# A change to a kernel

A Trainium2 kernel in raw Bass. Each change is traced through the code before it is run; then its result is given, and at the end why.

## The inputs

From the reference program:

~~~python
D_MODEL = 1024
BATCH = 1
SEQ = 512
DEPTH = 2
GRID_W = 64
CTX_LEN = 256
N_MIXERS = 2
N_SSD_LAYERS = (DEPTH + N_MIXERS - 1) // N_MIXERS
N_ATTN_LAYERS = DEPTH // N_MIXERS
EPS = 1e-6
SSD_EXPAND = 2
D_INNER = SSD_EXPAND * D_MODEL
SSD_HEADDIM = 64
SSD_HEADS = D_INNER // SSD_HEADDIM
SSD_GROUPS = 8
SSD_HPG = SSD_HEADS // SSD_GROUPS
D_STATE = 128
CONV_W = 5
SSD_CHUNK = 128
CONV_DIM = D_INNER + 2 * SSD_GROUPS * D_STATE
SSD_IN_DIM = 2 * D_INNER + 2 * SSD_GROUPS * D_STATE + 2 * SSD_HEADS
HEAD_DIM = 64
N_Q_HEADS = D_MODEL // HEAD_DIM
N_KV_HEADS = 4
Q_PER_KV = N_Q_HEADS // N_KV_HEADS
D_ATTN = N_Q_HEADS * HEAD_DIM
QKV_DIM = (N_Q_HEADS + 2 * N_KV_HEADS) * HEAD_DIM
ROPE_AXIS_DIM = HEAD_DIM // 2
ROPE_THETA = 10000.0
Q_BLOCK = 128
N_EXPERTS = 16
D_EXPERT = D_MODEL
EC_CAPACITY = 2
DEPTH_2 = 1
CHUNK = 64
N_MEM = 256
BRANCH_WIDTH = 512
N_BRANCH = 3
LRU_WIDTH = BRANCH_WIDTH
LRU_BLOCKS = 8
LRU_BLOCK = LRU_WIDTH // LRU_BLOCKS
CONV_WIDTH = 4
LRU_C = 8.0
def setup_inputs(seed=0):
    out = dict(first_inputs(seed))
    for name, value in second_inputs(seed + 1).items():
        if name != "x":
            out[name + "_2"] = value
    return out
def setup_inputs(seed=0):
    import zlib
    import numpy as np
    out = dict(_drawn_inputs(seed))
    spreads = {}
    factors = {'attn_q_norm_w': 8.0,
     'attn_k_norm_w': 8.0,
     'lru_b_a_2': 22.642,
     'lru_b_x_2': 8.0,
     'pool_scale_2': 4.909,
     'b_gate_2': 8.0,
     'g_mix_post_2': 3.454,
     'g_mem_pre_2': 4.44,
     'g_mem_kv_2': 2.959,
     'g_mem_post_2': 13.894,
     'g_ffn_pre_2': 11.422,
     'g_ffn_post_2': 22.021}
    for name, (base, spread) in spreads.items():
        noise = np.random.default_rng([zlib.crc32(name.encode()), seed]).standard_normal(out[name].shape)
        drawn = base * np.exp(spread * noise) if base else spread * noise
        out[name] = __import__('jax').numpy.asarray(drawn.astype(out[name].dtype))
    for name, factor in factors.items():
        out[name] = (out[name] * factor).astype(out[name].dtype)
    return out
~~~

## The kernel

This version passes the check below. Parts that the changes do not touch are left out, as marked.

~~~python
from contextlib import ExitStack
import numpy as np
import concourse.bass as bass
from concourse import mybir
F32 = mybir.dt.float32
F32R = mybir.dt.float32r
BF16 = mybir.dt.bfloat16
ALU = mybir.AluOpType
ACT = mybir.ActivationFunctionType
AX = mybir.AxisListType
P = 128
D = 1024
KD = D // P
LAT, CTX = 512, 256
NL, NC = LAT // P, CTX // P
NT = NL + NC
TOK = LAT + CTX
EPS = 1e-6
HALF = 512
DI = 2048
H = 32
HD = 64
# ... lines 23 to 28 left out
PADW = LATP + CTX + 2 * PADL
# ... lines 30 to 35 left out
SLOTS = 3
# ... lines 37 to 49 left out
class Ring:
# ... lines 51 to 58 left out
        self.ends = []
        self.hi, self.lo = env.hi, env.lo
        self.low_p, self.high_s = env.cut_sems
        self.act, self.highs = env.nc.scalar, 0
# ... lines 63 to 66 left out
        first, before = len(self.ends), self.marks
# ... lines 68 to 72 left out
        before, blocks_before, out = self.marks, self.blocks_p, []
# ... lines 74 to 85 left out
        k, ks, cols, _ = blocks[m]
# ... lines 87 to 95 left out
        k, ks, cols, _ = blocks[m]
# ... lines 97 to 108 left out
    def cut_rest(self, pool, blocks, views):
        for m in range(len(blocks)):
            self.highs += 1
            pool.wait_ge(self.high_s, self.highs)
# ... lines 113 to 116 left out
    def load_to(self, sp, end):
        while self.loaded < min(end, self.limit):
            k = self.loaded
            if k >= SLOTS:
                for sem, count in self.ends[k - SLOTS]:
                    sp.wait_ge(sem, count)
            src = self.plan[k]
            sp.dma_start(self.view(k, src.shape[1], src.shape[2]), src).then_inc(self.landed[k % SLOTS], 16)
            self.loaded += 1
    def wait(self, pe, k):
        pe.wait_ge(self.landed[k % SLOTS], 16 * (k // SLOTS + 1))
# ... lines 128 to 147 left out
        self.env = env
# ... lines 149 to 173 left out
        def _(pool):
            pool.sem_clear(range(other[0], other[-1] + 1))
# ... lines 176 to 187 left out
def carve_r(env, name, at, shape, dtype=F32R):
# ... lines 189 to 223 left out
        block = st.block()
        ps = env.ps
        @block.sync
        def _(sp):
            env.ring_.load_to(sp, 1)
            for i, s in enumerate(env.xin):
                sp.dma_start(env.x0[:, i, :], s).then_inc(env.x0_in, 16)
            env.ring_.load_to(sp, SLOTS)
# ... lines 232 to 257 left out
        def _(pe):
            pe.wait_ge(masks, 2)
            pe.wait_ge(loaded, 16 * (len(pieces) + 1))
            for t in range(tiles):
                pe.transpose(ps[:, t, 0:P], rows[:, t, :], env.ident[:]).then_inc(turned, 1)
        @block.vector
        def _(dve):
            for t in range(tiles):
                dve.wait_ge(turned, t + 1)
                dve.tensor_copy(env.cols[:, t * P:(t + 1) * P], ps[:, t, 0:P]).then_inc(copied, 1)
        @block.scalar
        def _(act):
            act.wait_ge(masks, 1)
            for src, t, r, k in pieces:
                act.dma_start(rows[r:r + k, t, :], src).then_inc(loaded, 16)
            act.dma_start(env.dtb[:], ins["ssd_dt_bias"].rearrange("a b c -> a (b c)")
                          .partition_broadcast(P)).then_inc(loaded, 16)
            act.wait_ge(loaded, 16 * (len(pieces) + 1))
            act.wait_ge(copied, 1)
            for v in range(2):
                act.activation(env.cond[:, :, v], env.cols[:, 8 * v:8 * v + 8], ACT.Silu)
def col(env, name, i=0):
    a = env.col_at[name] + i
    return env.cols[:, a:a + 1]
class Modulate:
    def __init__(self, env, st, chunks, banks, keep=()):
        self.env, self.chunks, self.banks, self.keep = env, chunks, banks, keep
# ... lines 285 to 296 left out
    def place(self, i):
# ... lines 298 to 311 left out
    def products(self, pe, i, k):
        env, bank = self.env, self.banks[0]
# ... lines 314 to 317 left out
        env.ring_.wait(pe, k)
# ... lines 319 to 347 left out
        env, (layer, c) = self.env, self.chunks[i]
# ... lines 349 to 359 left out
    def store(self, sp):
        for i, (layer, c) in enumerate(self.chunks):
            if c // 2 in self.keep:
                sp.wait_ge(self.added, i + 1)
                sp.dma_start(self.env.mod_dram[layer, :, c * HALF:(c + 1) * HALF], self.rows[:, self.place(i)]).then_inc(self.stored, 16)
    def kept(self, sp):
        sp.wait_ge(self.stored, 16 * sum(c // 2 in self.keep for _, c in self.chunks))
def prologue(env, base, hT):
# ... lines 368 to 371 left out
    with Stage(env, base) as st:
# ... lines 373 to 377 left out
        scaled, turned, out, high, low = (st.sem("rows_scaled"), st.sem("turned"), st.sem("features_out"), st.sem("high_parts"),
                                          st.sem("low_parts"))
        at = [mod.end(i) for i in range(mod.n)]
        block = st.block()
        @block.sync
        def _(sp):
            mod.start(sp)
            ring.load_to(sp, len(ring.ends) + SLOTS)
        @block.gpsimd
        def _(pool):
            mod.prepare(pool)
            for n, (o, m, u, k) in enumerate(groups):
                pool.wait_ge(out, n + 1)
                pool.tensor_copy(hh[:, k, o:o + m], whole[:, n % 4, 0:m]).then_inc(high, 1)
# ... lines 392 to 409 left out
        def _(act):
            for i in range(NT):
                act.wait_ge(env.x0_in, 16 * NT)
                act.drain()
                act.activation(junk, x[:, i, :], ACT.Square, scale=float(D) ** -0.5, accum_out=ss[:, i:i + 1]).then_inc(squared, 1)
# ... lines 415 to 419 left out
            for i in range(NT):
                act.activation(x[:, i, :], x[:, i, :], ACT.Copy, scale=rstd[:, i:i + 1]).then_inc(scaled, 1)
# ... lines 422 to 424 left out
            for n, (o, m, u, k) in enumerate(groups):
                act.wait_ge(turned, n + 1)
                if n >= 4:
                    act.wait_ge(low, n - 3)
                act.activation(whole[:, n % 4, 0:m], ps[:, n % 4, 0:m], ACT.Identity, scale=mc(1, u, k), bias=mc(0, u, k)).then_inc(out, 1)
        @block.vector
        def _(dve):
            dve.wait_ge(squared, NT)
            dve.tensor_scalar(ss, ss, EPS, None, ALU.add).then_inc(eps_in, 1)
            dve.wait_ge(rooted, 1)
            dve.reciprocal(rstd, rstd).then_inc(inverse, 1)
            for i in range(mod.n):
                mod.add(dve, i)
                mod.file(dve, i)
            for n, (o, m, u, k) in enumerate(groups):
                dve.wait_ge(high, n + 1)
                dve.tensor_tensor(hl[:, k, o:o + m], whole[:, n % 4, 0:m], hh[:, k, o:o + m], ALU.subtract).then_inc(low, 1)
def products(pe, out, x, y, start, stop):
    if not isinstance(x, tuple):
        return pe.matmul(out, x, y, start=start, stop=stop)
    for n, (a, b) in enumerate(((x[0], y[0]), (x[0], y[1]), (x[1], y[0]))):
        mm = pe.matmul(out, a, b, start=start and n == 0, stop=stop and n == 2)
    return mm
def norm_turn(env, base, src, hT, groups, width=D, token_out=None, load=None, keep=None, ssd=False):
# ... lines 449 to 452 left out
    with Stage(env, base) as st:
# ... lines 454 to 472 left out
        block = st.block()
# ... lines 474 to 492 left out
        def _(pool):
            if ssd:
                pool.wait_ge(d_in, 16)
                for i in range(nt):
                    pool.wait_ge(xt_in[i % 2], 16 * (i // 2 + 1))
                    v = xb[:, i % 2, :].rearrange("p (h e) -> p h e", e=HD)
                    pool.tensor_tensor(v, v, dsk.unsqueeze(2).broadcast_to([P, H, HD]), ALU.mult).then_inc(dx, 1)
        @block.scalar
        def _(act):
            for i in range(nt + 2):
# ... lines 503 to 513 left out
                if ssd and i >= 2:
                    act.wait_ge(inverse, i - 1)
                    act.activation(xn[:, i - 2, :], src[:, t0 + i - 2, :], ACT.Copy, scale=rstd[:, i - 2:i - 1]).then_inc(scaled, 1)
            n = 0
            for gi, (_, m, sc, sh) in enumerate(groups):
                for k in range(kd):
                    if parts:
# ... lines 521 to 523 left out
                        act.activation(whole[:, n % 2, 0:m * P], ps[:, n % 8, 0:m * P], ACT.Identity,
                                       scale=sc(k), bias=sh(k) if sh else 0.0).then_inc(out[n % 2], 1)
                    elif k % 2 == 1:
                        act.wait_ge(turned, n + 1)
                        o = groups[gi][0] * P
                        act.activation(hT[:, k, o:o + m * P], ps[:, n % 8, 0:m * P], ACT.Identity,
                                       scale=sc(k), bias=sh(k) if sh else 0.0).then_inc(out[1], 1)
# ... lines 531 to 599 left out
def ssd_project(env, t, base):
# ... lines 601 to 603 left out
    with Stage(env, base) as st:
# ... lines 605 to 635 left out
        block = st.block()
# ... lines 637 to 724 left out
        def _(pool):
            mod.prepare(pool)
            ring.cut(pool, blocks, views)
# ... lines 728 to 766 left out
        def _(dve):
# ... lines 768 to 793 left out
            width = PADW - 4
            for f in range(ft):
# ... lines 796 to 806 left out
                for j in range(1, TAPS):
                    dve.drain()
                    last = dve.scalar_tensor_tensor(c, pad[:, f % 2, j:j + width], col(env, "ssd_conv_w", j * 32 + f), c,
# ... lines 810 to 813 left out
def ssd_scan(env, t, base):
# ... lines 815 to 817 left out
    with Stage(env, base) as st:
# ... lines 819 to 836 left out
        block = st.block()
        steps = []
# ... lines 839 to 842 left out
        def _(sp):
            env.ring_.load_to(sp, len(env.ring_.ends) + SLOTS)
            v = lambda x, m: x[:, m % 2, :].rearrange("p (g c) -> p g c", g=G)
            for m, (d, i, c) in enumerate(steps):
                if m >= 2:
                    sp.wait_ge(st_s, (m - 1) * G)
                tok = slice(c * P, (c + 1) * P)
                sp.dma_start(xdt[:, m % 2, :], env.x_dram[c, :, :]).then_inc(in_s[m % 2], 16)
                sp.dma_start(v(bt, m), env.bt_dram[:, :, tok]).then_inc(in_s[m % 2], 16)
                sp.dma_start(v(ct, m), env.ct_dram[:, :, tok]).then_inc(in_s[m % 2], 16)
                sp.dma_start(bk[:, m % 2, :], env.b_dram[c, :, :]).then_inc(in_s[m % 2], 16)
# ... lines 854 to 926 left out
        def _(pool):
            pool.wait_ge(sums_e, 1)
            hv = lambda x: x.rearrange("p (h e) -> p h e", e=HD)
            def scale_x(m, g0, g1):
# ... lines 931 to 938 left out
                last = pool.tensor_tensor(hv(xde[:, m % 2, w]), hv(xdt[:, m % 2, w]), sp_(de), ALU.mult)
# ... lines 940 to 992 left out
def project_add(env, base, X, hT, kd, tiles, gate=None, norm=None, load=None):
# ... lines 994 to 1018 left out
        block = st.block()
        @block.gpsimd
        def _(pool):
            if parts:
                ring.cut_rest(pool, cuts, views)
        @block.sync
        def _(sp):
            for j, r in enumerate(rows):
                sp.dma_start(spread[:, j, :], r.partition_broadcast(P)).then_inc(rows_in, 16)
            for i, s in load or ():
                sp.dma_start(X[:, i, :], s).then_inc(x_in, 16)
            ring.load_to(sp, len(ring.ends) + SLOTS)
# ... lines 1031 to 1100 left out
def dispatch(env, layer, X, nt):
# ... lines 1102 to 1106 left out
    with Stage(env, X_END) as st:
# ... lines 1108 to 1132 left out
        block = st.block()
# ... lines 1134 to 1159 left out
        def _(pool):
            pool.memset(aff, -1.0).then_inc(cleared, 1)
            pool.wait_ge(rows_in, 16 * (1 + 2 * len(segs)))
            for u in range(len(segs)):
                pool.tensor_scalar(gain[:, u, :], gain[:, u, :], 1.0, None, ALU.add)
                pool.drain()
                last = pool.tensor_tensor(gain[:, u, :], gain[:, u, :], weight, ALU.mult)
# ... lines 1167 to 1211 left out
        def _(act):
            for i in range(nt):
                act.wait_ge(turned, 2 * i + 1)
                act.activation(xT[:, 0:4, i * P:(i + 1) * P], ps[:, 2 * (i % 3), :].rearrange("p (k t) -> p k t", k=4),
                               ACT.Copy).then_inc(out_a, 1)
                act.drain()
                act.activation(junk, X[:, i, :], ACT.Square, scale=float(D) ** -0.5, accum_out=ss[:, i:i + 1]).then_inc(squared, 1)
            act.wait_ge(eps_in, 1)
            act.activation(rstd, ss, ACT.Sqrt).then_inc(rooted, 1)
            act.wait_ge(centred, 1)
            act.activation(lg, lg, ACT.Exp).then_inc(exped, 1)
        @block.vector
        def _(dve):
# ... lines 1225 to 1266 left out
            for u, (o, m) in enumerate(segs):
                last = dve.tensor_tensor(aff[:, 0:m, 32 * u:32 * u + E], lg[:, o:o + m, :],
# ... lines 1269 to 1292 left out
def experts(env, layer, X, nt):
# ... lines 1294 to 1299 left out
    with Stage(env, 0) as st:
# ... lines 1301 to 1315 left out
        block = st.block()
# ... lines 1317 to 1321 left out
        def _(sp):
# ... lines 1323 to 1328 left out
            for sem, count in lows(CHUNKS * (E - 1) + SLOTS):
# ... lines 1330 to 1338 left out
        def _(pool):
# ... lines 1340 to 1351 left out
            def low(m):
                pool.wait_ge(high, m + 1)
                pool.tensor_tensor(lo(m), raw(m), hi(m), ALU.subtract).then_inc(low_p, 1)
# ... lines 1355 to 1368 left out
        def _(pe):
# ... lines 1370 to 1375 left out
            def products(out, x, xl, k, h, l, first, last):
                a, b = x[:, k * S:(k + 1) * S], xl[:, k * S:(k + 1) * S]
                pe.matmul(out, a, h, start=first, stop=False)
                pe.matmul(out, a, l, start=False, stop=False)
                return pe.matmul(out, b, h, start=False, stop=last)
            def by_rows(m, k, bank, x, xl):
                ready(m)
                for n in range(2):
                    w = slice(n * HALF, (n + 1) * HALF)
                    mm = products(ps[0:S, bank + n, :], x, xl, k, hi(m)[:, w], lo(m)[:, w], k == 0, k == KD - 1)
                mm.then_inc(used, 1)
            def by_columns(m, k, bank, x, xl):
                ready(m)
                for q in range(2):
                    w = slice(q * HALF, (q + 1) * HALF)
                    mm = products(ps[0:S, bank, :], x, xl, k + q, hi(m)[:, w], lo(m)[:, w], k + q == 0, k + q == KD - 1)
# ... lines 1392 to 1431 left out
        def _(act):
            def highs(a, b):
                for m in range(a, min(b, NB * E)):
                    if m % BLOCKS == 0:
                        feed.wait(act, layer, m // NB, m // BLOCKS % CHUNKS)
                    if m >= DEEP:
                        act.wait_ge(used, m - DEEP + 1)
                    act.activation(hi(m), raw(m), ACT.Copy).then_inc(high, 1)
# ... lines 1440 to 1446 left out
            highs(0, 3)
            gathered_high(0)
            for e in range(E):
                o = NB * e
                highs(o + 3, o + 16)
# ... lines 1452 to 1454 left out
                highs(o + 16, o + 22)
                hidden_high(e, 0)
                highs(o + 22, o + 26)
                hidden_high(e, 1)
                highs(o + 26, o + 27)
# ... lines 1460 to 1462 left out
        def _(dve):
# ... lines 1464 to 1482 left out
            def expert_rows(e):
# ... lines 1484 to 1486 left out
                for n in range(2):
                    w = slice(n * HALF, (n + 1) * HALF)
                    dve.scalar_tensor_tensor(y[e % 2][:, w], ps[0:S, 4 + n, :], env.gates[0:S, e:e + 1], g2[:, w],
# ... lines 1490 to 1514 left out
def project(env, base, jobs):
    ps, ring = env.ps, env.ring_
    with Stage(env, base) as st:
# ... lines 1518 to 1521 left out
        views = {cuts[0][0] + c: ring.view(cuts[0][0] + c, kd, width) for c, (kd, width, _) in enumerate(jobs)}
        block = st.block()
        @block.sync
        def _(sp):
            ring.load_to(sp, len(ring.ends) + SLOTS)
        @block.gpsimd
        def _(pool):
            ring.cut_rest(pool, cuts, views)
        @block.tensor
        def _(pe):
            g = m = 0
            for kd, _, blocks in jobs:
                for ks, cols, groups in blocks:
                    pe.wait_ge(ring.low_p, b0 + m + 1)
                    hi, lo = (ring.part(x, m, ks, cols) for x in (ring.hi, ring.lo))
                    for j, (operands, rows, n, _) in enumerate(groups):
                        if ks.start == 0 and g + j >= 8:
                            pe.wait_ge(left, g + j - 7)
                        for k in range(ks.start, ks.stop):
                            q = k - ks.start
                            x, y = operands(k, (hi[:, q, :], lo[:, q, :]))
                            mm = products(pe, ps[0:rows, (g + j) % 8, 0:n], x, y, k == 0, k == kd - 1)
# ... lines 1544 to 1576 left out
def turn(env, base, src, hT, nt, kd):
    ps = env.ps
    with Stage(env, base) as st:
        turned, left = st.sem("turned"), st.sem("copied")
        block = st.block()
        @block.tensor
        def _(pe):
            for k in range(kd):
                if k >= 8:
                    pe.wait_ge(left, k - 7)
                for t in range(nt):
                    tr = pe.transpose(ps[:, k % 8, t * P:(t + 1) * P], src[:, t, k * P:(k + 1) * P], env.ident[:])
                tr.then_inc(turned, 1)
        @block.vector
        def _(dve):
            for k in range(kd):
                dve.wait_ge(turned, k + 1)
                dve.tensor_copy(hT[:, k, :], ps[:, k % 8, 0:nt * P]).then_inc(left, 1)
# ... lines 1595 to 1601 stand in the diff
    with Stage(env, base) as st:
        prob = st.sb("probabilities", [P, 2, most])
        pT = st.sb("probabilities_turned", [P, 2, most])
        sm = st.sb("masked_scores", [P, 2, most]) if masked else None
        stat = st.sb("row_stats", [P, 4, 4])
# ... lines 1607 to 1616 stand in the diff
                q, k, keys = steps[n][:3]
                if n >= 2:
                    pe.wait_ge(prob_s, n - 1)
                    pe.wait_ge(shift, n - 1)
                for a in range(0, keys, HALF):
                    b = min(a + HALF, keys)
                    mm = pe.matmul(ps[:, 2 * (n % 2) + a // HALF, 0:b - a], q, k[:, a:b], start=True, stop=True)
                mm.then_inc(score, 1)
            def turn_probabilities(n):
# ... lines 1626 to 1629 left out
                for t in range(steps[n][2] // P):
                    tr = pe.transpose(ps[:, 4 + t // 4, (t % 4) * P:(t % 4 + 1) * P], prob[:, n % 2, t * P:(t + 1) * P], env.ident[:])
                tr.then_inc(turned, 1)
            def output(n):
                keys, values = steps[n][2], steps[n][4]
# ... lines 1635 to 1639 left out
                for t in range(kt):
                    mm = pe.matmul(ps[:, 6 + n % 2, 0:width], pT[:, n % 2, t * P:(t + 1) * P], values[t], start=t == 0, stop=t == kt - 1)
                mm.then_inc(outs, 1)
            scores(0)
            scores(1)
            for n in range(len(steps)):
                turn_probabilities(n)
# ... lines 1647 to 1658 stand in the diff
                    act.wait_ge(turned, n - 1)
                if n >= 4:
                    act.wait_ge(left, n - 3)
                src = sm[:, n % 2, 0:keys] if mask is not None else ps[:, 2 * (n % 2):2 * (n % 2) + 2, :].rearrange("p a b -> p (a b)")[:, 0:keys]
                act.activation(prob[:, n % 2, 0:keys], src, ACT.Exp, scale=scale, bias=stat[:, n % 4, 1:2],
                               accum_out=stat[:, n % 4, 2:3])
# ... lines 1665 to 1671 stand in the diff
                keys = steps[n][2]
                dve.wait_ge(turned, n + 1)
                if keys > HALF:
                    dve.tensor_copy(pT[:, n % 2, HALF:keys], ps[:, 5, 0:keys - HALF]).then_inc(pT_v, 1)
                else:
                    dve.drain().then_inc(pT_v, 1)
            def finish(n):
# ... lines 1679 to 1681 left out
                dve.tensor_scalar(steps[n][5], ps[:, 6 + n % 2, 0:width], stat[:, n % 4, 3:4], None, ALU.mult).then_inc(left, 1)
            for n, (_, _, keys, mask, _, _) in enumerate(steps):
# ... lines 1684 to 1693 left out
                dve.tensor_scalar(stat[:, n % 4, 1:2], stat[:, n % 4, 0:1], -scale, None, ALU.mult).then_inc(shift, 1)
# ... lines 1695 to 1698 left out
            copy_turned(len(steps) - 1)
            finish(len(steps) - 2)
            finish(len(steps) - 1)
def attend_heads(env, base, heads, keys, scale, width):
    ps = env.ps
    kt, n_steps = keys // P, NL * len(heads)
    with Stage(env, base) as st:
# ... lines 1706 to 1711 left out
        block = st.block()
# ... lines 1713 to 1717 left out
        def _(sp):
            env.ring_.load_to(sp, len(env.ring_.ends) + SLOTS)
        @block.tensor
        def _(pe):
# ... lines 1722 to 1740 left out
            def output(h):
# ... lines 1742 to 1746 left out
                for t in range(kt):
                    mm = pe.matmul(ps[0:width, 6 + h % 2, :], heads[h][2][t], pT[:, h % 2, t * LAT:(t + 1) * LAT],
# ... lines 1749 to 1760 left out
        def _(act):
# ... lines 1762 to 1765 left out
            def leave(h):
                act.wait_ge(outs, h + 1)
                act.activation(heads[h][3][0], ps[0:width, 6 + h % 2, :], ACT.Copy).then_inc(high, 1)
            for n in range(n_steps):
# ... lines 1770 to 1773 left out
                act.activation(prob[:, n % 2, :], src, ACT.Exp, scale=scale, bias=stat[:, n % 4, 1:2], accum_out=stat[:, n % 4, 2:3])
# ... lines 1775 to 1782 left out
        def _(dve):
# ... lines 1784 to 1793 left out
            def leave(h):
                dve.wait_ge(high, h + 1)
                hi, lo = heads[h][3]
                dve.tensor_tensor(lo, ps[0:width, 6 + h % 2, :], hi, ALU.subtract).then_inc(left, 1)
            def maximum(n):
# ... lines 1799 to 1802 left out
                dve.tensor_scalar(stat[:, n % 4, 1:2], stat[:, n % 4, 0:1], -scale, None, ALU.mult).then_inc(shift, 1)
# ... lines 1804 to 1812 left out
def attend_pairs(env, base, pairs, keys, scale):
# ... lines 1814 to 1816 left out
    with Stage(env, base) as st:
# ... lines 1818 to 1825 left out
        block = st.block()
# ... lines 1827 to 1835 left out
        def _(sp):
            env.ring_.load_to(sp, len(env.ring_.ends) + SLOTS)
# ... lines 1838 to 1957 left out
def qk_prepare(env, base, q, kv, qT, kT):
    ps, ins = env.ps, env.ins
    n_q, n_k = NL * QH, NT * KVH
    with Stage(env, base) as st:
        sq = st.sb("squares", [P, NL * D])
        sq2 = st.sb("products", [P, NT * KVH * HD])
# ... lines 1964 to 1971 left out
        block = st.block()
# ... lines 1973 to 1975 left out
        def _(sp):
            sp.dma_start(wq, ins["attn_q_norm_w"][0].partition_broadcast(P)).then_inc(w_in, 16)
            sp.dma_start(wk, ins["attn_k_norm_w"][0].partition_broadcast(P)).then_inc(w_in, 16)
            sp.dma_start(cos, ins["rope_cos"].rearrange("(t p) c -> p t c", p=P)).then_inc(w_in, 16)
            sp.dma_start(sin, ins["rope_sin"].rearrange("(t p) c -> p t c", p=P)).then_inc(w_in, 16)
            mod.start(sp)
            env.ring_.load_to(sp, len(env.ring_.ends) + SLOTS)
            mod.store(sp)
            mod.kept(sp)
        @block.gpsimd
        def _(pool):
            mod.prepare(pool)
        @block.scalar
        def _(act):
            act.wait_ge(eps_in, 1)
            act.activation(ss, ss, ACT.Sqrt).then_inc(rooted, 1)
            for i in range(mod.n):
                mod.copy(act, i)
# ... lines 1994 to 2057 left out
        def _(pe):
            for i in range(mod.n):
                mod.products(pe, i, at_mod[i])
# ... lines 2061 to 2073 left out
def norm_rows(env, base, X, nt, weight):
    with Stage(env, base) as st:
# ... lines 2076 to 2079 left out
        block = st.block()
        @block.sync
        def _(sp):
            sp.dma_start(row, weight.partition_broadcast(P)).then_inc(w_in, 16)
        @block.scalar
        def _(act):
            for t in range(nt):
                act.drain()
                act.activation(junk, X[:, t, :], ACT.Square, scale=float(D) ** -0.5, accum_out=ss[:, t:t + 1]).then_inc(squared, 1)
            act.wait_ge(eps_in, 1)
            act.activation(ss, ss, ACT.Sqrt).then_inc(rooted, 1)
        @block.vector
        def _(dve):
            dve.wait_ge(squared, nt)
            dve.tensor_scalar(ss, ss, EPS, None, ALU.add).then_inc(eps_in, 1)
            dve.wait_ge(rooted, 1)
            dve.reciprocal(ss, ss)
            dve.drain()
            dve.wait_ge(w_in, 16)
            for t in range(nt):
                dve.scalar_tensor_tensor(X[:, t, :], X[:, t, :], ss[:, t:t + 1], row, ALU.mult, ALU.mult)
PAD3, PAD15 = TAPS2 - 1, 15
class Gates:
    def __init__(self, env, st, h, chunks, banks, bufs):
        ring = env.ring_
        self.env, self.h, self.chunks, self.banks, self.bufs = env, h, chunks, banks, bufs
        self.n = 4 * len(chunks)
        self.gs = st.sb("gates", [P, bufs, LAT])
        self.ready, self.stored = st.sem("gates_ready"), [st.sem(f"gates{i}_stored") for i in range(bufs)]
        self.first, self.cut = len(ring.ends), 0
        self.cuts, self.m0, self.b0 = ring.take_cut([[(ALL_K, tile(f), 1) for f in range(4)] for _ in chunks])
        self.views = {self.first + c: ring.view(self.first + c, KD, HALF) for c in range(len(chunks))}
    def highs(self, act, units):
        self.cut = self.env.ring_.cut_after(act, self.cuts, self.views, self.cut, self.m0 + units)
    def low(self, pool, u):
        ring = self.env.ring_
        ring.highs += 1
        pool.wait_ge(ring.high_s, ring.highs)
        ring.cut_low(pool, self.cuts, self.views, u)
    def products(self, pe, u):
        ring = self.env.ring_
        if u >= 2:
            pe.wait_ge(self.ready, u - 1)
        pe.wait_ge(ring.low_p, self.b0 + u + 1)
        hi, lo = (ring.part(x, u, ALL_K, tile(u % 4)) for x in (ring.hi, ring.lo))
        for k in range(KD):
            mm = products(pe, self.env.ps[:, self.banks[u % 2], :], (hi[:, k, :], lo[:, k, :]), tuple(x[:, k, :] for x in self.h),
                          k == 0, k == KD - 1)
        mm.then_inc(ring.done, 1)
    def sigmoid(self, act, u):
        dg, n = self.chunks[u // 4] // 3, self.chunks[u // 4] % 3
        act.wait_ge(self.env.ring_.done, self.m0 + u + 1)
        if u >= self.bufs:
            act.wait_ge(self.stored[u % self.bufs], 16 * (u // self.bufs))
        act.activation(self.gs[:, u % self.bufs, :], self.env.ps[:, self.banks[u % 2], :], ACT.Sigmoid,
                       bias=col(self.env, "b_gate_2", n * KD + dg * 4 + u % 4)).then_inc(self.ready, 1)
        self.highs(act, u + 1)
    def store(self, sp):
        ring = self.env.ring_
        for u in range(self.n):
            if u % 4 == 0:
                ring.load_to(sp, self.first + u // 4 + SLOTS)
            sp.wait_ge(self.ready, u + 1)
            sp.dma_start(self.env.gate_dram[4 * self.chunks[u // 4] + u % 4, :, :], self.gs[:, u % self.bufs, :]) \
                .then_inc(self.stored[u % self.bufs], 16)
        ring.load_to(sp, len(ring.ends) + SLOTS)
        for stored in self.stored:
            sp.wait_ge(stored, 16 * self.n // self.bufs)
def recurrence(env, base, lx, gate, yT, h, chunks):
    ps, ins = env.ps, env.ins
    with Stage(env, base) as st:
# ... lines 2151 to 2159 left out
        gates = Gates(env, st, h, chunks, (4, 5), 1)
        block = st.block()
        @block.sync
        def _(sp):
            sp.wait_ge(zeroed, 1)
            for m, name in enumerate(("lru_w_a_2", "lru_w_x_2")):
                for b in range(2):
                    src = ins[name][0].rearrange("(c b) i j -> b i c j", b=2)[b]
                    dst = wg[b * 64:(b + 1) * 64, m, :].rearrange("p (c j) -> p c j", c=4)[:, :, b * 64:(b + 1) * 64]
                    sp.dma_start(dst, src).then_inc(w_in, 16)
            gates.store(sp)
        @block.gpsimd
        def _(pool):
            for u in range(gates.n):
                gates.low(pool, u)
        @block.tensor
        def _(pe):
            gates.products(pe, 0)
            pe.wait_ge(w_in, 64)
            for c in range(4):
                if c == 2:
                    gates.products(pe, 1)
                    gates.products(pe, 2)
# ... lines 2183 to 2188 left out
            for u in range(3, gates.n):
                gates.products(pe, u)
        @block.scalar
        def _(act):
            act.wait_ge(neg, 1)
            act.activation(sp_[1], sp_[1], ACT.Exp).then_inc(ex, 1)
            gates.highs(act, 0)
            gates.sigmoid(act, 0)
            act.wait_ge(scl, 1)
            for pair in ((0, 1), (2, 3)):
# ... lines 2199 to 2205 left out
                for c in pair:
                    act.activation(w2[:, c % 2, :], ri[:, c % 2, 0, :], ACT.Tanh, scale=sp_[5][:, c:c + 1])
# ... lines 2208 to 2211 left out
                for u in (1, 2) if pair[0] == 0 else range(3, gates.n):
                    gates.sigmoid(act, u)
        @block.vector
        def _(dve):
# ... lines 2216 to 2227 left out
            for c in range(4):
                u = ua[:, c, :]
                dve.tensor_scalar(u, lx[:, c, 0:LAT], col(env, "conv_w_2", c), col(env, "conv_b_2", c), ALU.mult, ALU.add)
                for j in range(1, TAPS2):
                    dve.drain()
                    last = dve.scalar_tensor_tensor(u, lx[:, c, j:j + LAT], col(env, "conv_w_2", 4 * j + c), u, ALU.mult, ALU.add)
# ... lines 2234 to 2252 left out
def index_masks(env, base, qi, ki, wi, mask, pl, yT, r, h, chunks):
    ps = env.ps
    heads, chunk, top_k = 8, 64, 128
    with Stage(env, base) as st:
# ... lines 2257 to 2269 left out
        gates = Gates(env, st, h, chunks, (4, 5), 2)
        block = st.block()
        order = [(t, h) for t in range(NL) for h in range(heads)]
        @block.sync
        def _(sp):
            sp.dma_start(wp, env.ins["w_pool_2"][0].rearrange("g c d -> c g d")).then_inc(w_in, 16)
            gates.store(sp)
        @block.tensor
        def _(pe):
            def logits(t):
                for h in range(heads):
                    n = heads * t + h
                    if n >= 4:
                        pe.wait_ge(relu, n - 3)
# ... lines 2284 to 2290 stand in the diff
            pe.wait_ge(w_in, 16)
            pe.wait_ge(relu, len(order))
            for g in range(4):
                pe.wait_ge(*((ready, g + 1) if g < 2 else (ready_v, g - 1)))
                pe.matmul(ps[:, g, :], wp[:, g, :], pooled[:, g, :], start=True, stop=True).then_inc(mixed, 1)
# ... lines 2296 to 2310 left out
        def _(pool):
            for u in range(gates.n):
                gates.low(pool, u)
                if u == 5:
                    pool.wait_ge(counted, 1)
                    for g in (0, 1):
                        window(pool, g, sums).then_inc(ready, 1)
        @block.scalar
        def _(act):
            def relus(a, b):
                for n in range(a, b):
                    t = n // heads
                    act.wait_ge(logit, n + 1)
                    if n >= 4:
# ... lines 2325 to 2331 stand in the diff
                relus(upto[u], upto[u + 1])
            for g in range(4):
                act.wait_ge(mixed, g + 1)
                act.activation(yT[:, g, :], ps[:, g, :], ACT.Copy, scale=col(env, "pool_scale_2", g))
        @block.vector
        def _(dve):
# ... lines 2338 to 2373 left out
def merge(env, base, branches, acc, merged):
    ps, ring = env.ps, env.ring_
    with Stage(env, base) as st:
        gs = st.sb("gates", [P, 2, 4, LAT])
# ... lines 2378 to 2381 left out
        block = st.block()
        @block.sync
        def _(sp):
            for c in range(6):
                if c >= 2:
                    sp.wait_ge(used, 4 * (c - 1))
                sp.dma_start(gs[:, c % 2, :, :], env.gate_dram[4 * c:4 * c + 4, :, :].rearrange("f p t -> p f t")).then_inc(gates_in[c % 2], 16)
                ring.load_to(sp, first + c + SLOTS)
            ring.load_to(sp, len(ring.ends) + SLOTS)
        @block.tensor
        def _(pe):
            for c in range(6):
                n = c % 3
                ring.wait(pe, first + c)
                w = ring.view(first + c, 4, HALF)
                for f in range(4):
                    if c >= 2:
                        pe.wait_ge(used, 4 * (c - 2) + f + 1)
                    for k in range(4):
                        mm = pe.matmul(ps[:, 4 * (c % 2) + f, :], w[:, k, tile(f)], branches[n][:, k, :], start=k == 0, stop=k == 3)
                    mm.then_inc(ring.done, 1)
# ... lines 2403 to 2423 left out
def ffn_hidden(env, base, h, a):
    ps, ring = env.ps, env.ring_
    tiles = FF // P
    sizes = [min(4, tiles - 4 * c) for c in range(-(-tiles // 4))]
    with Stage(env, base) as st:
# ... lines 2429 to 2433 left out
        block = st.block()
        @block.sync
        def _(sp):
            ring.load_to(sp, len(ring.ends) + SLOTS)
        @block.tensor
        def _(pe):
            for c, m in enumerate(sizes):
                for part in range(2):
                    for f in range(m):
# ... lines 2443 to 2447 left out
                        for k in range(KD):
                            mm = products(pe, ps[:, 4 * part + f, :], (hi[:, k, :], lo[:, k, :]), tuple(x[:, k, :] for x in h),
# ... lines 2450 to 2452 left out
        def _(pool):
            ring.cut_rest(pool, cuts, views)
        @block.scalar
        def _(act):
            n = ring.cut_after(act, cuts, views, 0, m0)
            for c, m in enumerate(sizes):
                for f in range(m):
                    act.wait_ge(ring.done, m0 + 8 * c + f + 1)
                    if c >= 1:
                        act.wait_ge(used, 4 * (c - 1) + f + 1)
                    act.activation(sg[:, f, :], ps[:, f, :], ACT.Silu).then_inc(act_s, 1)
                    n = ring.cut_after(act, cuts, views, n, m0 + 8 * c + f + 1)
                for f in range(m):
                    n = ring.cut_after(act, cuts, views, n, m0 + 8 * c + m + f + 1)
# ... lines 2467 to 2478 left out
def store(env, X, out):
    with Stage(env, X_END) as st:
        stored = st.sem("stored")
        block = st.block()
        @block.sync
        def _(sp):
            sp.dma_start(out[0].rearrange("(t p) d -> p t d", p=P), X[:, 0:NL, :]).then_inc(stored, 16)
            sp.wait_ge(stored, 16)
def build(nc, ins, out):
    env = Env()
    env.nc, env.ins, env.out, env.stage, env.col_at = nc, ins, out, 0, {}
    def dram(name, shape):
        return nc.dram_tensor(name, shape, F32).ap()
    env.mod_dram = dram("mod_rows_dram", (2, 2, 6 * D))
    env.gate_dram = dram("gate_dram", (24, P, LAT))
    env.rows_dram = dram("rows_dram", (NL, P, D))
    env.xn_dram = [dram(f"normed_rows{i}", (n, D)) for i, n in enumerate((TOK, LAT))]
    env.sum_dram = [dram(f"summed_rows{i}", (n, D)) for i, n in enumerate((TOK, LAT))]
    env.z_dram = dram("z_dram", (NT, P, DI))
    env.x_dram = dram("x_dram", (NT, P, DI))
    env.b_dram = dram("b_dram", (NT, P, G * NS))
    env.bt_dram = dram("bt_dram", (P, G, TOK))
    env.ct_dram = dram("ct_dram", (P, G, TOK))
    def kview(w, cols):
        return w[:, cols].rearrange("(k p) n -> p k n", p=P)
    with ExitStack() as es:
        sb = lambda name, shape: es.enter_context(nc.sbuf_tensor(name, shape, F32))
        env.tiles, env.area_at = 0, -(-nc.sbuf_base // 32) * 32
        env.area = sb("area", [P, AREA])
        env.ring = sb("ring", [P, SLOTS, SLOT])
        env.hi = es.enter_context(nc.sbuf_tensor("weights_high", [P, CUTS, CUT], F32R))
        env.lo = es.enter_context(nc.sbuf_tensor("weights_low", [P, CUTS, CUT], F32R))
        env.cols = sb("param_columns", [P, 3 * P])
        env.ident, env.ones, env.iota = sb("identity", [P, P]), sb("ones", [P, P]), sb("iota", [P, 16])
        env.picks = es.enter_context(nc.sbuf_tensor("picked_rows", [PICKS, E], mybir.dt.uint32))
        env.gates = sb("picked_gates", [PICKS, E])
        env.ident_b = es.enter_context(nc.sbuf_tensor("identity_bf16", [P, P], BF16))
        env.mask_b = es.enter_context(nc.sbuf_tensor("order_mask", [P, 2, P], BF16))
        env.tri = sb("triangles", [P, 4, P])
        env.cond, env.modc = sb("conditions", [P, KD, 2]), sb("modulation_columns", [P, 4, 2, KD])
        env.dtb, env.zero = sb("dt_bias", [P, 2 * H]), sb("zero", [P, 8])
        env.ps = es.enter_context(nc.psum_tensor("ps", [P, 8, HALF], F32))
        env.landed = [es.enter_context(nc.semaphore(f"slot{i}_landed")) for i in range(SLOTS)]
        env.marks = es.enter_context(nc.semaphore("matmul_marks"))
        env.mod_used, env.mods = es.enter_context(nc.semaphore("mod_chunks_used")), 0
        env.x0_in = es.enter_context(nc.semaphore("first_rows_in"))
        env.cut_sems = [es.enter_context(nc.semaphore(n)) for n in ("low_parts_by_pool", "high_parts_by_marks")]
        env.fed = [es.enter_context(nc.semaphore(f"expert_chunk{i}_landed")) for i in range(CHUNKS)]
        env.gathered = [es.enter_context(nc.semaphore(f"{n}_rows_gathered")) for n in ("even", "odd")]
        env.added = es.enter_context(nc.semaphore("expert_rows_added"))
# ... lines 2529 to 2533 left out
        env.sem_banks = [nums for _, nums in banks]
        for held, _ in banks:
            held.close()
        chunks = []
        halves = lambda w, a, b: [kview(w, slice(c, min(c + HALF, b))) for c in range(a, b, HALF)]
        ada = [halves(ins["ada_w"][i], 0, 6 * D) for i in range(2)]
        chunks += ada[0][:4]
# ... lines 2541 to 2543 left out
        for n, chunk in enumerate(halves(w, 0, DI) + halves(w, DI + nx, DI + nx + 2 * H) + halves(w, DI, DI + nx)):
            chunks += [chunk] + between[n:n + 1]
        w = ins["ssd_out_w"][0]
        for n in range(2):
            for c in range(2):
                chunks.append(kview(w[c * D:(c + 1) * D, :], slice(n * HALF, (n + 1) * HALF)))
        moe_at = [len(chunks)]
        chunks += halves(ins["attn_qkv_w"][0], 0, 1536) + ada[1][4:] + halves(ins["attn_out_w"][0], 0, D)
        moe_at.append(len(chunks))
        w = ins["w_in_2"][0]
        chunks += halves(w, 0, 2048) + halves(w, 2048, 2176) + halves(w, 2176, 2688) + halves(w, 2688, 2760)
        for c in range(6):
            a = 2760 + c % 3 * D + c // 3 * HALF
            chunks += halves(w, a, a + HALF)
        for c in range(6):
            chunks += halves(ins["w_branch_2"][0, c % 3], c // 3 * HALF, (c // 3 + 1) * HALF)
        chunks += halves(ins["w_out_2"][0], 0, D)
        chunks += halves(ins["w_mem_q_2"][0], 0, HALF) + halves(ins["w_mem_kv_2"][0], 0, D) + halves(ins["w_mem_o_2"][0], 0, D)
        w = ins["w_ffn_in_2"][0]
        for a in range(0, FF, HALF):
            b = min(a + HALF, FF)
            chunks += halves(w, a, b) + halves(w, FF + a, FF + b)
        w = ins["w_ffn_out_2"][0]
        for n in range(2):
            for a in range(0, FF, D):
                chunks.append(kview(w[a:min(a + D, FF), :], slice(n * HALF, (n + 1) * HALF)))
        moe_at.append(len(chunks))
        env.ring_, env.moe_at = Ring(env, chunks), moe_at
        env.ring_.limit = moe_at[0]
        env.feed = Feed(env)
        X = carve(env, 0, [P, NT, D])
# ... lines 2575 to 2577 left out
        base = 2 * NT * 2 * H
# ... lines 2579 to 2582 left out
        env.x0, env.xin = carve(env, b1, [P, NT, D]), [src for _, src in xin]
# ... lines 2584 to 2590 left out
        norm_turn(env, base + 2 * NT * DI, t.y, t.yT, [(0, NL, nw, None), (NL, NC, nw, None)], width=DI, token_out=t.y, ssd=True)
# ... lines 2592 to 2597 left out
        hp = tuple(carve_r(env, "h_parts", at + n * KD * TOK, [P, KD, TOK]) for n in range(2))
        norm_turn(env, at + 2 * KD * TOK, X, hp, [(0, NL, mc(1, 0), mc(0, 0)), (NL, NC, mc(1, 1), mc(0, 1))])
        half = slice(0, HALF)
        jobs = [(KD, HALF, tokens(hp, half, [(t_, copy_to(q[:, t_, n * HALF:(n + 1) * HALF])) for t_ in range(NL)]))
                for n in range(2)]
        jobs.append((KD, HALF, tokens(hp, half, [(t_, copy_to(kv[:, t_, :])) for t_ in range(NT)])))
# ... lines 2604 to 2614 left out
        project_add(env, at, X, oT, KD, list(range(NL)), gate=(lambda i: 0, [env.mod_dram[1, 0, 2 * D:3 * D]]))
        moe(env, 1, X, NL)
        norm_rows(env, X_END, X, NL, ins["final_norm_w"])
        NLD = NL * D
        hp = tuple(carve_r(env, "h_parts", (1 + n) * NLD, [P, KD, LAT]) for n in range(2))
        norm_turn(env, 3 * NLD, X, hp, [(0, NL, lambda k: col(env, "g_mix_pre_2", k), None)])
        spent = at = 3 * NLD
        part, place = {}, {}
        for name, shape in (("lx", [P, 4, PAD3 + LAT]), ("gate", [P, 4, LAT]), ("pool", [P, 4, PAD15 + LAT]), ("q", [P, 4, LAT]),
                            ("qi", [P, 4, LAT]), ("k", [P, LAT]), ("ki", [P, LAT]), ("v", [P, NL, HD]), ("wi", [P, NL, 8]),
                            ("ya", [P, 4, LAT]), ("yb", [P, 4, LAT]), ("yc", [P, 4, LAT])):
            part[name], place[name] = carve(env, at, shape), at
            at += int(np.prod(shape[1:]))
        all_ = slice(0, LAT)
        def wide(name, pad, func=ACT.Copy):
            def copies(f):
                dst = part[name][:, f, pad:pad + LAT]
                def go(act, s):
                    if pad:
                        act.activation(part[name][:, f, 0:pad], s[:, 0:pad], ACT.Copy, scale=0.0)
                    return act.activation(dst, s, func)
                return go
            return (KD, HALF, [features(hp, tile(f), all_, copies(f)) for f in range(4)])
        def twice(dst):
# ... lines 2639 to 2641 left out
            return features(hp, slice(0, HD), all_, copies)
        jobs = [wide("lx", PAD3), wide("gate", 0, ACT.Gelu_apprx_tanh), wide("pool", PAD15), wide("q", 0)]
        jobs.append((KD, 2 * HD, [twice(part["k"])]
                     + tokens(hp, slice(HD, 2 * HD), [(t_, copy_to(part["v"][:, t_, :])) for t_ in range(NL)])))
        jobs.append(wide("qi", 0))
        jobs.append((KD, HD + 8, [twice(part["ki"])]
                     + tokens(hp, slice(HD, HD + 8), [(t_, copy_to(part["wi"][:, t_, :])) for t_ in range(NL)])))
        project(env, at, jobs)
# ... lines 2650 to 2656 stand in the diff
            for h in range(8):
# ... lines 2658 to 2664 stand in the diff
        project_add(env, 5 * NLD, X, mT, KD, list(range(NL)), norm=ins["g_mix_post_2"][0])
        NM = 2
        mem = carve(env, 3 * NLD, [P, NM, D])
        mh = tuple(carve_r(env, "memory_parts", 3 * NLD + (1 + n) * NM * D, [P, KD, NM * P]) for n in range(2))
        at = 3 * NLD + 3 * NM * D
        norm_turn(env, at, mem, mh, [(0, NM, lambda k: col(env, "g_mem_kv_2", k), None)],
                  load=[(i, ins["mem_2"][0, i * P:(i + 1) * P, :]) for i in range(NM)])
        norm_turn(env, at, X, hp, [(0, NL, lambda k: col(env, "g_mem_pre_2", k), None)])
# ... lines 2673 to 2676 left out
        project(env, at, [(KD, HALF, [features(hp, tile(f), all_, copy_to(qT[:, f, :])) for f in range(4)]),
# ... lines 2678 to 2681 left out
        project_add(env, at, X, oT, 4, list(range(NL)), norm=ins["g_mem_post_2"][0])
        norm_turn(env, 3 * NLD, X, hp, [(0, NL, lambda k: col(env, "g_ffn_pre_2", k), None)], keep=env.rows_dram)
        ah = tuple(carve_r(env, "hidden_parts", 3 * NLD + n * FF // P * LAT, [P, FF // P, LAT]) for n in range(2))
        ffn_hidden(env, 0, hp, ah)
        project_add(env, NLD, X, ah, FF // P, list(range(NL)), norm=ins["g_ffn_post_2"][0],
                    load=[(i, env.rows_dram[i, :, :]) for i in range(NL)])
        store(env, X, out)
# ... lines 2689 to 2717 left out
~~~

## The check

Each version is built for the chip and then run in the instruction-level simulator with its race detector on. The run must end, and the outputs must be finite and agree with the reference within bounds. A version can fail by a data race, a semaphore race, a deadlock, NaN or inf, wrong values, a read of memory that it has not written, or a refusal by the build. The simulator fills memory that was never written with NaN and refuses most reads of bytes that still belong to an earlier tile. The race detector takes semaphore waits and drains, with what follows from them, as order. Queue order serves between TensorE's matmuls and transposes, except in the row-tile case below; on another engine it does not order a compute instruction's write after an earlier compute instruction's read, whatever the distance. It also counts as data races, when nothing orders them, two engines on one PSUM bank and 32-partition quadrant, reads included; two matmuls from different row tiles of one tiling mode into one bank and quadrant; and two Pool instructions in which different Q7 cores both read or both write the same 16 partitions, the cores being counted from each operand's start partition. A wait on an engine's compute instruction covers its earlier compute instructions. Most reads of SBUF or PSUM bytes last written under another tensor's name are refused, padding included.

## Change 1, to the kernel above

~~~diff
--- before.py
+++ after.py
@@ -1595,7 +1595,7 @@
         @block.sync
         def _(sp):
             env.ring_.load_to(sp, len(env.ring_.ends) + SLOTS)
-def attend(env, base, steps, scale, width):
+def attend(env, base, steps, scale, width, h, chunks):
     ps = env.ps
     most = max(s[2] for s in steps)
     masked = any(s[3] is not None for s in steps)
@@ -1607,10 +1607,16 @@
         score, shift, prob_s, turned = st.sem("scores"), st.sem("shift_ready"), st.sem("probabilities"), st.sem("turned")
         pT_a, pT_v, outs, left = (st.sem("turned_copied_by_act"), st.sem("turned_copied_by_dve"), st.sem("outputs"),
                                   st.sem("outputs_left"))
+        assert most <= HALF
+        gates = Gates(env, st, h, chunks, (1, 3), 2)
         block = st.block()
         @block.sync
         def _(sp):
-            env.ring_.load_to(sp, len(env.ring_.ends) + SLOTS)
+            gates.store(sp)
+        @block.gpsimd
+        def _(pool):
+            for u in range(gates.n):
+                gates.low(pool, u)
         @block.tensor
         def _(pe):
             def scores(n):
@@ -1647,12 +1653,15 @@
                 if n + 2 < len(steps):
                     scores(n + 2)
                 output(n)
+                if n % 4 == 2:
+                    gates.products(pe, n // 4)
         @block.scalar
         def _(act):
             def copy_turned(n):
                 act.wait_ge(turned, n + 1)
                 w = min(steps[n][2], HALF)
                 act.activation(pT[:, n % 2, 0:w], ps[:, 4, 0:w], ACT.Copy).then_inc(pT_a, 1)
+            gates.highs(act, 0)
             for n, (_, _, keys, mask, _, _) in enumerate(steps):
                 act.wait_ge(shift, n + 1)
                 if n >= 2:
@@ -1665,7 +1674,10 @@
                 act.drain().then_inc(prob_s, 1)
                 if n >= 1:
                     copy_turned(n - 1)
+                if n % 4 == 0 and n > 0:
+                    gates.sigmoid(act, n // 4 - 1)
             copy_turned(len(steps) - 1)
+            gates.sigmoid(act, gates.n - 1)
         @block.vector
         def _(dve):
             def copy_turned(n):
@@ -2284,7 +2296,7 @@
                     b = slice((h % 2) * 64, (h % 2 + 1) * 64)
                     pe.matmul(ps[:, n % 4, 0:(t + 1) * P], qi[b, h // 2, t * P:(t + 1) * P], ki[b, 0:(t + 1) * P],
                               start=True, stop=True).then_inc(logit, 1)
-            for t, units in enumerate(((0, 2), (2, 3), (3, 7), (7, gates.n))):
+            for t, units in enumerate(((0, 2), (2, 3), (3, 5), (5, gates.n))):
                 logits(t)
                 for u in range(*units):
                     gates.products(pe, u)
@@ -2325,7 +2337,7 @@
                         act.wait_ge(used, n - 3)
                     act.activation(r[:, n % 4, 0:(t + 1) * P], ps[:, n % 4, 0:(t + 1) * P], ACT.Relu, scale=64 ** -0.5).then_inc(relu, 1)
             gates.highs(act, 0)
-            upto = (4, 8, 12, 20, 20, 24, 24, 28, 28, 28) + (32,) * (gates.n - 9)
+            upto = (4, 8, 12, 20, 20, 28, 28, 32, 32)
             relus(0, upto[0])
             for u in range(gates.n):
                 gates.sigmoid(act, u)
@@ -2650,7 +2662,7 @@
         recurrence(env, place["yb"], part["lx"], part["gate"], part["ya"], hp, (0, 1))
         mask = carve(env, spent, [P, NL, LAT])
         index_masks(env, place["yc"], part["qi"], part["ki"], part["wi"], mask, part["pool"], part["yb"], part["gate"], hp,
-                    (2, 3, 4, 5))
+                    (2, 3))
         o = carve(env, spent + NL * LAT, [P, NL, LAT])
         steps = []
         for t_ in range(NL):
@@ -2658,7 +2670,7 @@
                 b, keys = slice((h % 2) * HD, (h % 2 + 1) * HD), (t_ + 1) * P
                 steps.append((part["q"][b, h // 2, t_ * P:(t_ + 1) * P], part["k"][b, :], keys, mask[:, t_, 0:keys],
                               [part["v"][:, k, :] for k in range(t_ + 1)], o[:, t_, h * HD:(h + 1) * HD]))
-        attend(env, place["yc"], steps, HD ** -0.5, HD)
+        attend(env, place["yc"], steps, HD ** -0.5, HD, hp, (4, 5))
         turn(env, at, o, part["yc"], NL, 4)
         mT = tuple(carve_r(env, "merged_parts", spent + n * NLD, [P, KD, LAT]) for n in range(2))
         merge(env, NLD, [part["ya"], part["yb"], part["yc"]], carve(env, spent + 2 * NLD, [P, 4, LAT]), mT)
~~~

### Trace

1. Hunks in order.
 - `attend` gains parameters `h, chunks`.
 - Its body adds `assert most <= HALF`, a `Gates` on PSUM banks (1, 3) with 2 buffers (SBUF `gates`, three semaphores), `gates.store(sp)` in place of the plain `load_to`, and a Pool function running `gates.low`.
 - PE runs `gates.products(pe, n // 4)` when `n % 4 == 2`.
 - ScalarE runs `gates.highs(act, 0)` first, `sigmoid(n // 4 - 1)` at n = 4, 8, ..., and one more at the end.
 - `index_masks` gets new unit ranges on PE and a new `upto` on ScalarE.
 - `build` gives chunks (2, 3) to `index_masks`, and hp with (4, 5) to `attend`.

2. Unit counts in `attend`. `steps` has NL * 8 = 32 entries and `gates.n` = 4 * 2 = 8. PE hits n = 2, 6, ..., 30, so u = 0..7. ScalarE hits n = 4, 8, ..., 28, so u = 0..6, then `gates.sigmoid(act, gates.n - 1)` gives u = 7. Pool and SP also cover 0..7. All four engines agree on eight.

3. Do banks 1 and 3 meet any other access? `most` is 4 * 128 = 512, so the assert holds. Scores go to `2 * (n % 2) + a // HALF` with a = 0 only: banks 0 and 2. Transposes use `4 + t // 4` with t < 4: bank 4. Bank 5 is touched only if `keys > HALF`, which never holds. Outputs use 6 and 7. The printed `ps[:, 2 * (n % 2):2 * (n % 2) + 2, :]` view is flattened and cut to `0:keys`, at most 512 words, so it stays in the first bank; with a mask it is not used at all. The DVE score reads at 1684 to 1693 are left out; scores exist only in banks 0 and 2. Banks 1 and 3 belong to the gates alone.

4. Reuse of a gate bank. Unit 2 writes bank 1 again: `pe.wait_ge(self.ready, u - 1)` waits for ready ≥ 1, which sigmoid 0 increments after reading bank 1. Unit 7 on bank 3 waits for ready ≥ 6, sigmoid 5. The Trainium skill asks that PSUM be guarded by bank and quadrant with the increment on the producing instruction; `.then_inc(self.ready, 1)` is on the activation and `.then_inc(ring.done, 1)` on the last matmul. Each group also begins with `start=True` in a bank with no second open group.

5. Row tiles: scores use K = 64 at partitions 0 or 64 by the parity of h, which equals the parity of n, so bank 0 always takes one row tile and bank 2 the other. The gates use all 128 rows in other banks. No two row tiles share a bank.

6. Can PE and ScalarE block each other in `attend`? First trip: PE at n = 2 does turn 2, scores 4, output 2, then products 0, which needs low 0. `gates.highs(act, 0)` comes before the ScalarE loop and Pool follows it. Output 2 needs copy_turned(2), made at ScalarE n = 3. At n = 4 ScalarE does exp 4, copy_turned(3), then sigmoid 0. copy_turned(3) needs PE's turn 3, which is after products 0, and products 0 has no need of ScalarE n = 4. No cycle.
 Middle: PE n = 14 runs products 3, needing ready ≥ 2 (sigmoid 1, ScalarE n = 8) and low 3. Even if only one cut slot were free at a time, high 3 comes by `self.highs(act, u + 1)` after sigmoid 2 at ScalarE n = 12, and sigmoid 2 waits on PE n = 10. Fine.
 Last: products 7 at PE n = 30 needs sigmoid 5 (n = 24) and a cut, at the latest after sigmoid 6 (n = 28). Sigmoid 7 follows copy_turned(31), which needs PE's turn 31, also after products 7. Fine.

7. SP and the gate buffers. Sigmoid 2 writes `gs` slot 0 after `stored[0]` ≥ 16, sigmoid 6 after ≥ 48. The end waits are 16 * 8 / 2 = 64 on each, and each semaphore gets four stores. A store on one semaphore begins only after a sigmoid that waited for the previous store there, so two DMAs never share a count in flight. `load_to(sp, self.first + u // 4 + SLOTS)` at u = 4 waits for the end of chunk `first`, whose four blocks were cut before products 3, and ready 4 has been seen. No wait depends on a later SP instruction.

8. Ring order. The plan holds gate chunks c = 0..5 in sequence; recurrence takes 0, 1, `index_masks` 2, 3, `attend` 4, 5, and the `Gates` objects are made in that order. `ring.highs += 1` likewise runs in program order once per unit. `gate_dram` rows are 8..15 and 16..23 of 24, and `merge` reads all after SP's final waits. Its counts of `marks` and blocks stay the same in total: 16 units as before. The bodies of `cut_after` and `cut_low` are left out; both are called exactly as in `index_masks`.

9. Is hp still intact in `attend`? NLD = 4096; hp lies at 4096..12288. `mask` is at 12288..14336 and `o` at 14336..16384. `attend` scratch starts at `place["yc"]` = 28008. `index_masks` writes mask, yb, gate and its own scratch from 28008. Nothing writes under another name into hp until `merge` at base NLD, a later stage. The operands are the F32R pair already used.

10. Space: `attend` scratch becomes 1024 * 3 + 16 + 1024 = 4112 words, ending at 32120 of AREA. AREA is left out; the growth is 4 KiB per partition. Semaphores become 8 + 3 = 11, with bank sizes left out. Any other caller of `attend` would be in left-out lines; `attend_pairs` and `attend_heads` are separate functions.

11. `index_masks` with eight units. `upto` has nine entries, as `upto[u + 1]` with u = 7 needs. PE logit n waits for relu ≥ n - 3.
 - Relus 0..3 let logits reach n = 7, then products 0, 1. After sigmoid 0 relus reach 8; after sigmoid 1, 12.
 - Logit 15 needs relu 12: reached. Products 2 follows; sigmoid 2, relus to 20.
 - Logit 23 needs 20: reached. Products 3, 4; sigmoids 3, 4 with none between; relus 20..27.
 - Logits 24..27 need at most relu 24, available. Logit 31 needs 28: reached. Products 5, 6, 7; sigmoid 5, sigmoid 6, relus to 32, sigmoid 7.
 Every sigmoid finds its products reachable, and 32 relus meet `pe.wait_ge(relu, len(order))`.

12. Does Pool's `pool.wait_ge(counted, 1)` after low 5 now deadlock? The line that increments `counted` is left out. The old PE order ran products 6, and so low 6, before logits(3), with ScalarE at 24 relus; that version ends, so `counted` needs nothing beyond 24 relus. Now low 6 is needed only after logits(3). Relus 20..27 precede sigmoid 5, so the 24 are done without low 6. u = 5 still occurs among 8 units, so `ready` reaches 2 for PE.

13. Weighing: counts, banks, waits and lifetimes all close. The riskiest access is PE writing banks 1 and 3 beside softmax traffic, closed by `assert most <= HALF` and the `ready` wait. What remains is unseen, such as AREA, the semaphore bank sizes and any second caller of `attend`. The forecast is a pass.

Verdict before the run: it passes the check (chance of passing: 90 in 100).

### Result

The version passed the check. It also gave the right result on a Trainium2 chip.

## Why change 1 passed

A near version deadlocked:

~~~text
DeadlockException: Deadlock detected!
simulate(): machine quiescent with 22 timeline(s) still parked — deadlock:
  Core 0: ACT waits for PE, PE waits for ACT.
  Core 0: ACT is stuck at I-26620 (EventSemaphore, just before kernel.py:2146): matmul_marks (Sem103) is 203 and must be >= 204. PE I-26421 (Matmult, kernel.py:446) would add 1, but comes 28 instructions after I-26389, where PE is stuck; 143 more instructions would add to it.
  Core 0: PE is stuck at I-26389 (Matmult, kernel.py:2297): relu_done_20 (Sem155) is 24 and must be >= 25. ACT I-26624 (Activation, kernel.py:2338) would add 1, but comes 3 instructions after I-26620, where ACT is stuck; 7 more instructions would add to it.
[cut]
~~~

From that version to this one:

~~~diff
--- before.py
+++ after.py
@@ -2338,5 +2338,5 @@
                     act.activation(r[:, n % 4, 0:(t + 1) * P], ps[:, n % 4, 0:(t + 1) * P], ACT.Relu, scale=64 ** -0.5).then_inc(relu, 1)
             gates.highs(act, 0)
-            upto = (4, 8, 12, 20, 20, 24, 28, 28, 32)
+            upto = (4, 8, 12, 20, 20, 28, 28, 32, 32)
             relus(0, upto[0])
             for u in range(gates.n):
~~~

The fragile place is `index_masks`, where ScalarE mixes relus with gate sigmoids and PE mixes logits with gate products. The change moves units 5 and 6 behind `logits(3)`.

Logit n waits `pe.wait_ge(relu, n - 3)`, so logit 31 needs 28 relus before products 5 can issue. Sigmoid 5 waits for products 5. ScalarE must therefore issue 28 relus before sigmoid 5. `relus(upto[u], upto[u + 1])` after sigmoid 4 does this: `upto[5]` is 28. Of PE, relus 24 to 27 need only logits 24 to 27, which need at most 24 relus, so nothing circles between PE and ScalarE.

The near version had 24 there. Its message shows PE stuck with `relu_done_20` at 24, needing 25, which is logit 28. ACT is stuck at `matmul_marks` 203, needing 204, which a matmul of `products` would add. With `upto[5]` at 24, the wait that ScalarE meets after relu 23 is that of sigmoid 5, for products 5. The relu that would add 1 stands 3 instructions later on ACT, and 7 more follow it: relus 24 to 31.

The earlier passing kernel also had 24 at that index. There `(3, 7)` put products 5 and 6 before `logits(3)`, and relus 24 to 27 followed sigmoid 6.

The deciding rule comes from the code's in-order waits, confirmed by the message.

The trace in hindsight. The forecast was right. Step 11 decided it: it ran the relu counts against the logit waits and reached 28 before sigmoid 5.

Recounted: attend scratch 3 * 1024 + 16 + 1024 = 4112 words, ending at 32120; 8 units in `index_masks` and 8 in `attend`; logit 31 needs 28 relus.

Step 10 left AREA, the semaphore bank sizes and any second caller of `attend` open; the pass settles that none breaks this build. Step 8 rested on the left-out bodies of `cut_after` and `cut_low`, and step 3 on left-out DVE score reads. Step 12 inferred the `counted` condition from the earlier kernel's order, since the increment is not printed.

To carry over. When units are moved across a block of waits on one engine, recompute the other engine's interleaving table: every count the block needs must be issued before the first wait on a unit now behind it.
